# A change to a kernel

A Trainium2 kernel in raw Bass. Each change is traced through the code before it is run; then its result is given, and at the end why.

## The inputs

From the reference program:

~~~python
D_MODEL = 1024
BATCH = 1
SEQ = 256
DEPTH = 4
GRID_W = 64
CTX_LEN = 256
N_MIXERS = 3
N_RWKV = (DEPTH + 2) // 3
N_SSD = (DEPTH + 1) // 3
N_ATTN = DEPTH // 3
NORM_EPS = 1e-6
RW_HEAD = 64
RW_HEADS = D_MODEL // RW_HEAD
RW_DECAY_LORA = 64
RW_A_LORA = 64
RW_GATE_LORA = 128
RW_GN_EPS = 64e-5
SSD_INNER = 2 * D_MODEL
SSD_HEAD = 64
SSD_HEADS = SSD_INNER // SSD_HEAD
SSD_GROUPS = 8
SSD_STATE = 128
SSD_CONV = 3
SSD_CHUNK = 64
SSD_CONV_DIM = SSD_INNER + 2 * SSD_GROUPS * SSD_STATE
SSD_IN_DIM = SSD_INNER + SSD_CONV_DIM + 2 * SSD_HEADS
AT_HEADS = 16
AT_KV_HEADS = 4
AT_HEAD = 64
AT_WINDOW = 128
AT_BLOCK = 128
ROPE_BASE = 10000.0
FFN_DIM = 2816
FFN_CONV = 3
kernel_name = 'hybrid_rwkv_ssd_swa_flow_backbone'
~~~

The reference program's inputs, by name, type and shape:

~~~text
x: float32 [1, 256, 1024]
c: float32 [1, 1024]
ctx: float32 [1, 256, 1024]
c_ctx: float32 [1024]
ada_w: float32 [4, 1024, 6144]
ada_b: float32 [4, 6144]
norm1_g: float32 [4, 1024]
norm2_g: float32 [4, 1024]
ffn_w_in: float32 [4, 1024, 5632]
ffn_conv: float32 [4, 3, 5632]
ffn_w_out: float32 [4, 2816, 1024]
final_g: float32 [1024]
rw_mu: float32 [2, 6, 1024]
rw_wr: float32 [2, 1024, 1024]
rw_wk: float32 [2, 1024, 1024]
rw_wv: float32 [2, 1024, 1024]
rw_wo: float32 [2, 1024, 1024]
rw_w0: float32 [2, 2, 1024]
rw_w1: float32 [2, 2, 1024, 64]
rw_w2: float32 [2, 2, 64, 1024]
rw_a0: float32 [2, 2, 1024]
rw_a1: float32 [2, 2, 1024, 64]
rw_a2: float32 [2, 2, 64, 1024]
rw_g1: float32 [2, 1024, 128]
rw_g2: float32 [2, 128, 1024]
rw_kk: float32 [2, 1024]
rw_ka: float32 [2, 1024]
rw_rk: float32 [2, 16, 64]
rw_ln_g: float32 [2, 1024]
rw_ln_b: float32 [2, 1024]
ssd_w_in: float32 [1, 1024, 6208]
ssd_conv_w: float32 [1, 3, 4096]
ssd_conv_b: float32 [1, 4096]
ssd_dt_bias: float32 [1, 2, 32]
ssd_a_log: float32 [1, 2, 32]
ssd_d: float32 [1, 32]
ssd_norm_g: float32 [1, 2048]
ssd_w_out: float32 [1, 2048, 1024]
at_w_qkv: float32 [1, 1024, 1536]
at_w_o: float32 [1, 1024, 1024]
at_sink: float32 [1, 16]
~~~

## The kernel

This version passes the check below. Parts that the changes do not touch are left out, as marked.

~~~python
from contextlib import ExitStack, contextmanager
import concourse.bass as bass
from concourse import mybir
P = 128
D = 1024
KD = D // P
CTX = 256
SEQ = 256
T = CTX + SEQ
SEG = 256
NCH = T // P
DEPTH = 4
F = 2816
# ... lines 14 to 20 stand in the diff
LOG_W = 0.6065306597126334
MID = 38.8
HEADS = 16
SSD_IN = 6208
INNER = 2048
NEG = -1.0e30
ORDER = [[0, 1, 2, 3], [1, 0, 3, 2]]
# ... lines 28 to 31 left out
CONST = ["ident", "mean", "blk", "cent", "blkmean", "ones", "mask8", "lev8", "lev16", "lev32", "lev64",
# ... lines 33 to 35 left out
class Counts:
# ... lines 37 to 39 left out
    def mark(self, sem, label, n=1):
        name = getname(sem)
        self.now[name] = self.now.get(name, 0) + n
        assert label is None or label not in self.marks, label
        if label is not None:
            self.marks[label] = (name, self.now[name], self.loop_name)
        return n
    def at(self, label, i=None, back=0):
        if self.draft is None:
            return 1
        name, value, loop = self.draft.marks[label]
        if loop is None:
            return value
        step, trips = self.draft.loops[loop][name]
        if i is None:
            return value + (trips - 1) * step
        value -= back * step
        assert value >= 1, (label, value)
        return i * step + value
    def here(self, sem, i=None):
        name = getname(sem)
        value = self.now.get(name, 0)
# ... lines 62 to 65 left out
        step, _ = self.draft.loops[self.loop_name][name]
        return i * step + value
    def end(self, sem, stage):
        self.ends[(getname(sem), stage)] = self.now.get(getname(sem), 0)
    def ended(self, sem, stage):
        return 1 if self.draft is None else self.draft.ends.get((getname(sem), stage), 0)
    @contextmanager
    def loop(self, eng, name, trips):
        before = dict(self.now)
# ... lines 75 to 78 left out
        for sem, v in list(self.now.items()):
            step = v - before.get(sem, 0)
            if step:
                self.loops.setdefault(name, {})[sem] = (step, trips)
                self.now[sem] = before.get(sem, 0) + trips * step
def getname(sem):
    return sem if isinstance(sem, str) else sem.name
def program(nc, a, out, draft, scratch, layers=range(DEPTH), mixers=True, only=range(DEPTH)):
    C = Counts(draft)
    ctx = ExitStack()
    with ctx:
# ... lines 90 to 93 left out
        PS = ctx.enter_context(nc.psum_tensor("PS", [P, 8, 512], F32))
# ... lines 95 to 99 left out
        WORK = sb("WORK", WORK_N)
# ... lines 101 to 104 left out
        MC = sb("MC", 5)
        SC = sb("SC", KD, 2)
        SEGS = (slice(0, SEG), slice(SEG, T))
        def const(name, n=1):
            c = CONST.index(name)
            return K[:, c * P:(c + n) * P]
        pe_done = sem("pe_done")
        w_used = sem("w_used")
        act_done = sem("act_done")
        vec_done = sem("vec_done")
# ... lines 115 to 128 left out
        w2_used = sem("w2_used")
        PROGRESS = (pe_done, w_used, act_done, vec_done, pool_done)
        pe, act, vec, pool, sp = nc.tensor, nc.scalar, nc.vector, nc.gpsimd, nc.sync
        def enter(eng, own, stage):
            for s in PROGRESS:
                if s not in own and C.ended(s, stage) > 0:
                    eng.wait_ge(s, C.ended(s, stage))
        def leave(own, stage):
            for s in own:
                C.end(s, stage)
        def v(ins, label=None, i=None):
            ins.then_inc(vec_done, C.mark(vec_done, label))
            vec.wait_ge(vec_done, C.here(vec_done, i))
        def s(ins, label=None, i=None):
            ins.then_inc(act_done, C.mark(act_done, label))
            act.wait_ge(act_done, C.here(act_done, i))
        def g(ins, label=None, i=None):
            ins.then_inc(pool_done, C.mark(pool_done, label))
            pool.wait_ge(pool_done, C.here(pool_done, i))
        def load_unit(i, label, *parts):
            slot = C.now.get("unit", 0) % 2
            sp.wait_ge(w_used, C.here("unit", i) + 1)
            sp.sem_inc(loads_started, 1)
            C.mark("unit", None)
            for n, (dst, src) in enumerate(parts):
                last = n == len(parts) - 1
                sp.dma_start(dst(WR[:, slot]), src).then_inc(
                    w_loaded[slot], C.mark(w_loaded[slot], label if last else None, 16))
        def rows(w):
            return w.rearrange("(k p) n -> p k n", p=P)
        def unit(w, k0, nk, c0, nc_=P):
            return (lambda slot: slot[:, 0:nk, 0:nc_], w[:, k0:k0 + nk, bass.ds(c0, nc_)])
        def use_unit(i, label, outs, rhs, nk, first, last, m=P):
            slot = C.now.get("w_unit_pe", 0) % 2
            C.mark("w_unit_pe", None)
            pe.wait_ge(w_loaded[slot], C.at(label, i))
            for k in range(nk):
                mm = pe.matmul(outs, WR[:, slot, k, 0:m], rhs(k), start=first and k == 0, stop=last and k == nk - 1)
            mm.then_inc(w_used, C.mark(w_used, label + ".used"))
# ... lines 168 to 188 left out
        def columns(b, c0, n):
            return PV[:, bass.ds(c0 + first_column[b], n)]
        def start_sp():
            sp.dma_start(K[:, :], a["consts"]).then_inc(vec_loaded, C.mark(vec_loaded, "consts", 16))
            for b, parts in enumerate(blocks):
                r = 0
                for n, part in enumerate(parts):
                    sp.dma_start(ST[r:r + part.shape[0], b, :], part).then_inc(
                        vec_loaded, C.mark(vec_loaded, "params" if (b, n) == (16, len(parts) - 1) else None, 16))
                    r += part.shape[0]
            sp.dma_start(XIN[:, 0:2, :], a["ctx"][0].rearrange("(c p) d -> p c d", p=P)).then_inc(
                in_loaded, C.mark(in_loaded, None, 16))
            sp.dma_start(XIN[:, 2:4, :], a["x"][0].rearrange("(c p) d -> p c d", p=P)).then_inc(
# ... lines 202 to 229 left out
        def start_vec():
            vec.memset(MC[:, :], 0.0).then_inc(vec_done, C.mark(vec_done, None, LEAD))
# ... lines 232 to 245 left out
        def ada_sp():
            enter(sp, (), "start")
            w = rows(a["ada_w"][0])
            with C.loop(sp, "ada", 2) as i:
                for q in range(3):
                    sp.wait_ge(*((pe_done, C.at("ada.2", i, 1)) if q == 2 else (vec_done, C.at(f"ada.acc{q}", i, 1))))
                    sp.sem_inc(loads_started, 1)
                    sp.dma_start(ADA[:, q], w[:, :, bass.ds(i * 1536 + q * 512, 512)]).then_inc(
# ... lines 254 to 283 left out
        def mod_rows(l, tile, n, ps, label, i):
            bias = columns(3 * l, tile, n).unsqueeze(2).broadcast_to([P, n, 2])
# ... lines 286 to 304 left out
        def ride_pool(tag, l, i, n, tile):
            pool.wait_ge(vec_done, C.at(f"{tag}.acc", i, 1))
            pool.sem_inc(loads_started, 1)
            pool.dma_start(AW[:, 0:KD * n * P].rearrange("p (k c) -> p k c", k=KD),
                           rows(a["ada_w"][l])[:, :, bass.ds(tile * P, n * P)]).then_inc(
# ... lines 310 to 418 left out
        def taps(dst, src, w0, w2, lo, label=None, i=None):
# ... lines 420 to 497 left out
        def end_sp():
            for c in range(2):
                sp.wait_ge(act_done, C.at(f"o{c}1"))
                sp.dma_start(out[0, c * P:(c + 1) * P, :], OUT[:, c, :]).then_inc(stored, C.mark(stored, None, 16))
            sp.wait_ge(stored, C.here(stored))
# ... lines 503 to 677 left out
        CP = WORK[:, 10368:10384].rearrange("p (k m) -> p k m", k=4)
# ... lines 679 to 708 left out
        def ssd_pe(l, lo):
# ... lines 710 to 718 left out
            with C.loop(pe, "ssd", 8) as i:
# ... lines 720 to 729 left out
                for c in range(NCH):
                    cs = slice(c * P, (c + 1) * P)
# ... lines 732 to 736 left out
                for c in range(NCH):
                    for d in range(2):
                        ch = ORDER[d][c]
                        cs = slice(ch * P, (ch + 1) * P)
                        if c < NCH - 1:
                            if c:
                                pe.wait_ge(vec_done, C.at(f"ssd.st{c - 1}{d}", i))
# ... lines 744 to 761 left out
        def ssd_act(l, lo):
# ... lines 763 to 770 left out
            with C.loop(act, "ssd", 8) as i:
                act.wait_ge(vec_done, C.at("ssd.cp", i))
                act.wait_ge(pe_done, C.at("ssd.ms", i, 1))
                for q in range(4):
                    act.wait_ge(w_used, C.at(f"ssd.w{q}.used", i))
                    s(act.activation(XS[:, q, :], PS[:, q, :], ACT.Identity, scale=CP[:, 1, q:q + 1],
                                     bias=CP[:, 3, q:q + 1]), f"ssd.c{q}", i)
# ... lines 778 to 783 left out
                for q in range(2):
                    act.wait_ge(pe_done, C.at(f"ssd.xt{q}", i))
                    s(act.activation(XT[:, :, q * P:(q + 1) * P], PS[:, 6 + q, :].rearrange("p (c f) -> p c f", c=NCH),
                                     ACT.Copy), f"ssd.xtok{q}", i)
                act.wait_ge(pe_done, C.at("ssd.xt2", i))
                s(act.activation(BT[:, :, :], PS[:, 0, :].rearrange("p (c f) -> p c f", c=NCH), ACT.Copy), "ssd.bt", i)
# ... lines 790 to 799 left out
                s(act.activation(SQG[:, :, :], YT_[:, :, :], ACT.Square), "ssd.sq", i)
                act.wait_ge(pe_done, C.at("ssd.ms", i))
                s(act.activation(RSG, PS[:, 6, :], ACT.Ln, bias=MC[:, 0:1]), None, i)
                s(act.activation(RSG, RSG, ACT.Exp, scale=-0.5), "ssd.rs", i)
            leave((act_done,), f"mix{l}")
        def ssd_vec(l, lo):
            enter(vec, (vec_done,), f"n1{l}")
            Z, E, R, S, S2, Q, DT, AC_ = DTw
            vec.wait_ge(side_loaded[1], C.at("ssd.params"))
            for h in range(2):
                ph = slice(64 * h, 64 * h + 64)
                v(vec.tensor_copy(DCOL[ph, :], DALL[ph, :].rearrange("p (m h) -> p h m", h=2)[:, h, :]))
            vec.wait_ge(w_used, C.at("ssd.wdt.used"))
            v(vec.tensor_scalar(Z, PS[0:64, 0, :], DTB, None, ALU.add), "ssd.z")
            vec.wait_ge(act_done, C.at("ssd.e"))
            v(vec.tensor_scalar(R, E, 2.0, None, ALU.add))
            v(vec.reciprocal(R, R))
            v(vec.tensor_tensor(S, E, R, ALU.mult))
            v(vec.tensor_tensor(S2, S, S, ALU.mult))
            v(vec.tensor_scalar(Q, S2, 1.0 / 15, None, ALU.mult))
            for n in (13, 11, 9, 7, 5, 3):
                v(vec.scalar_tensor_tensor(Q, Q, 1.0 / n, S2, ALU.add, ALU.mult))
            v(vec.scalar_tensor_tensor(Q, Q, 1.0, S, ALU.add, ALU.mult))
            v(vec.tensor_scalar(Z, Z, 0.0, None, ALU.max))
            v(vec.scalar_tensor_tensor(DT, Q, 2.0, Z, ALU.mult, ALU.add))
            vec.wait_ge(act_done, C.at("ssd.a"))
            v(vec.tensor_scalar(ALOG, ALOG, -1.0, None, ALU.mult))
            v(vec.tensor_scalar(S, DT, ALOG, None, ALU.mult))
            for c in range(NCH):
                cs = slice(c * P, (c + 1) * P)
                v(vec.tensor_tensor_scan(AC_[:, cs], const("ones")[0:64, :], S[:, cs], 0.0, ALU.mult, ALU.add))
            b3 = lambda ap: ap[32:64, :].rearrange("p (c t) -> p c t", c=NCH)
            v(vec.tensor_tensor(b3(Q), b3(AC_)[:, :, P - 1:P].broadcast_to([32, NCH, P]), b3(AC_), ALU.subtract))
            v(vec.tensor_tensor(b3(AC_), b3(Q), b3(S), ALU.add), "ssd.acs")
# ... lines 834 to 838 left out
            with C.loop(vec, "ssd", 8) as i:
                v(vec.tensor_copy(CP[:, :, 0:2], cw[:, :, bass.ds(i * 2, 2)]), None, i)
                v(vec.tensor_copy(CP[:, :, 2], cw[:, :, i + 16]), None, i)
                v(vec.tensor_copy(CP[:, :, 3], cw[:, :, i + 24]), None, i)
                for d in range(2):
                    v(vec.tensor_copy(ACG[:, :, d, :], ACST[:, :, bass.ds(i * 4 + 32 * d, 4)]), None, i)
                    v(vec.tensor_copy(DTG[:, :, d, :], DTT[:, :, bass.ds(i * 4 + 32 * d, 4)]), None, i)
                v(vec.tensor_copy(DG, DCOL[:, bass.ds(i * 2, 2)]), None, i)
# ... lines 847 to 851 left out
                for d in range(2):
                    ends = ACB[:, 4 * d:4 * d + 4, :].rearrange("p e (c t) -> p c e t", c=NCH)[:, :, :, END[d]]
                    v(vec.tensor_tensor(TE[:, d, :, :], ends, ACG[:, :, d, :], ALU.subtract),
# ... lines 855 to 858 left out
                for d in range(2):
                    v(vec.tensor_tensor(XDT[:, d, :, :].rearrange("p c (e f) -> p c e f", e=4), xt4,
                                        DTG[:, :, d, :].unsqueeze(3).broadcast_to([P, NCH, 4, 64]), ALU.mult), None, i)
                vec.wait_ge(act_done, C.at("ssd.te", i))
                for d in range(2):
                    v(vec.tensor_tensor(XTE[:, d, :, :].rearrange("p c (e f) -> p c e f", e=4),
                                        XDT[:, d, :, :].rearrange("p c (e f) -> p c e f", e=4),
                                        TE[:, d, :, :].unsqueeze(3).broadcast_to([P, NCH, 4, 64]), ALU.mult), None, i)
                vec.wait_ge(pe_done, C.at("ssd.cb", i))
                for d in range(2):
                    v(vec.tensor_tensor(CBM[:, d, :, :], PS[:, 1, :].rearrange("p (c t) -> p c t", c=NCH),
                                        const(f"gi{d}").unsqueeze(1).broadcast_to([P, NCH, P]), ALU.mult), None, i)
# ... lines 871 to 874 left out
                v(vec.tensor_tensor(FS[:, :, :], FS[:, :, :], XS[:, 3, :].unsqueeze(1).broadcast_to([P, 8, T]),
                                    ALU.mult), "ssd.xte", i)
                def segs(c, d):
                    ch = ORDER[d][c]
                    for e in range(4):
                        v(vec.tensor_scalar(SEGM[:, d, e, :], ACB[:, 4 * d + e, ch * P:(ch + 1) * P],
                                            ACG[:, ch, d, e:e + 1], 0.0, ALU.subtract, ALU.min),
                          f"ssd.sg{c}{d}" if e == 3 else None, i)
                def gather(c, d):
                    ch = ORDER[d][c]
                    cs = slice(ch * P, (ch + 1) * P)
                    if c < NCH - 1:
                        vec.wait_ge(pe_done, C.at(f"ssd.yo{c}{d}", i))
                        if c:
                            v(vec.tensor_tensor(STT_[:, d, :].rearrange("p (e f) -> p e f", e=4),
                                                STT_[:, d, :].rearrange("p (e f) -> p e f", e=4),
                                                CD[:, d, ch, :].unsqueeze(2).broadcast_to([P, 4, 64]), ALU.mult),
                              None, i)
                            v(vec.tensor_tensor(STT_[:, d, :], STT_[:, d, :], PS[:, 4 + d, 0:256], ALU.add),
                              f"ssd.st{c}{d}", i)
                        else:
                            v(vec.tensor_copy(STT_[:, d, :], PS[:, 4 + d, 0:256]), f"ssd.st{c}{d}", i)
# ... lines 897 to 899 left out
                    if c % 2 == 0:
                        v(vec.tensor_copy(YT_[:, :, cs], y), f"ssd.y{c}{d}", i)
                    else:
                        v(vec.tensor_tensor(YT_[:, :, cs], YT_[:, :, cs], y, ALU.add), f"ssd.y{c}{d}", i)
# ... lines 904 to 906 left out
                for n, (c, d) in enumerate(steps):
                    ch = ORDER[d][c]
# ... lines 909 to 911 left out
                    v(vec.tensor_tensor(MM_[:, d, :, :], SEGM[:, d, :, :],
                                        CBM[:, d, ch, :].unsqueeze(1).broadcast_to([P, 4, P]), ALU.mult),
# ... lines 914 to 919 left out
                for m in range(2):
                    v(vec.scalar_tensor_tensor(YT_[:, m, :], XS[:, m, :], DG[:, m:m + 1], YT_[:, m, :], ALU.mult,
                                               ALU.add), None, i)
# ... lines 923 to 933 left out
        def work(n):
            _w[0] += n
            assert _w[0] <= WORK_N
            return WORK[:, _w[0] - n:_w[0]]
        TH, AL, GS = work(512), work(512), work(512)
        W2S, A2S, G2S = work(P), work(P), work(P)
        SD = work(1024).rearrange("p (d t) -> p d t", d=2)
        AD = work(1024).rearrange("p (d t) -> p d t", d=2)
        AR = work(2048).rearrange("p (d n t) -> p d n t", d=2, n=2)
        ARS = work(2048).rearrange("p (d n t) -> p d n t", d=2, n=2)
        PN = work(1024).rearrange("p (d t) -> p d t", d=2)
        KK, KF, BV, YT, BS = (work(512) for _ in range(5))
        KBT = work(1024).rearrange("p (d c f) -> p d c f", d=2, c=NCH)
        BNT = work(1024).rearrange("p (d c f) -> p d c f", d=2, c=NCH)
# ... lines 948 to 954 stand in the diff
            BIG[:, 12288 + 512 * n:12800 + 512 * n] for n in range(16)] + [work(512) for _ in range(6)]
        GM1, GM2 = ([[free.pop(0).rearrange("p (d n t) -> p d n t", d=2, n=2) for h in range(2)] for c in range(NCH)]
                    for _ in range(2))
        XTR = [free.pop(0) for c in range(NCH)]
        NB = [{n: free.pop(0) for n in (0, 2, 3, 4, 5)} for e in range(2)]
# ... lines 960 to 962 left out
        MIXES = (("r", 0), ("k", 2), ("v", 3))
        LORA = (("w", 1), ("a", 4), ("g", 5))
        LEVELS = ("lev8", "lev16", "lev32", "lev64")
        def trip_order(staging):
            first = [("I", 0, 0), ("I", 0, 1), ("T", 0), ("I", 0, 2), ("T", 1)] + [("I", 0, n) for n in range(3, 12)]
# ... lines 968 to 978 stand in the diff
                steps[kind](i, tile, t, *n)
        def rwkv_sp(l):
            j, t, b = l // 3, f"r{l}", f"r{l}b"
            for name, w in (("r", "rw_wr"), ("k", "rw_wk"), ("v", "rw_wv")):
                w = rows(a[w][j])
                with C.loop(sp, t + name, 4) as i:
# ... lines 985 to 990 left out
            enter(sp, (), f"n1{l}")
            w2 = a["rw_w2"][j].rearrange("d r n -> (d r) n")
            a2 = a["rw_a2"][j].rearrange("d r n -> (d r) n")
            def load_w2(label, col):
                sp.dma_start(W2S, w2[:, bass.ds(col, P)]).then_inc(side_loaded[3], C.mark(side_loaded[3], None, 16))
                sp.dma_start(A2S, a2[:, bass.ds(col, P)]).then_inc(side_loaded[3], C.mark(side_loaded[3], label, 16))
            def load_g2(label, col):
                sp.dma_start(G2S, a["rw_g2"][j][:, bass.ds(col, P)]).then_inc(g2_loaded, C.mark(g2_loaded, label, 16))
            load_w2(f"{t}p.s2", 0)
            with C.loop(sp, b, KD - 1) as i:
                sp.wait_ge(pe_done, C.at(f"{b}.gate", i, 1))
                sp.sem_inc(loads_started, 1)
                load_g2(f"{b}.g2", i * P)
                sp.wait_ge(w2_used, C.at(f"{b}.wa", i, 1))
                sp.sem_inc(loads_started, 1)
                load_w2(f"{b}.s2", i * P + P)
            sp.wait_ge(pe_done, C.at(f"{b}.gate"))
            load_g2(f"{t}z.g2", (KD - 1) * P)
            proj_sp(f"mo{l}", a["rw_wo"][j], 1)
        def rwkv_pe(l, lo):
# ... lines 1011 to 1024 left out
            def gram_kk(i, t, c, banks):
                for h in range(2):
                    hs = slice(64 * h, 64 * h + 64)
                    for d in range(2):
                        ch = ORDER[d][c]
                        cs = slice(ch * P, (ch + 1) * P)
                        mm = pe.matmul(PS[:, banks[h], 256 * d:256 * d + 256], AD[hs, d, cs], AR[hs, d, :, cs],
                                       start=True, stop=True)
                mm.then_inc(pe_done, C.mark(pe_done, f"{t}.g1{c}"))
            def gram_rest(i, t, c, banks):
                for h in range(2):
                    hs = slice(64 * h, 64 * h + 64)
                    for d in range(2):
                        ch = ORDER[d][c]
                        cs = slice(ch * P, (ch + 1) * P)
                        mm = pe.matmul(PS[:, 4 + h, d * P:(d + 1) * P], AR[hs, d, 0, cs], AD[hs, d, cs], start=True,
# ... lines 1041 to 1045 left out
                for h in range(2):
                    hs = slice(64 * h, 64 * h + 64)
                    for d in range(2):
                        ch = ORDER[d][c]
                        cs = slice(ch * P, (ch + 1) * P)
                        mm = pe.matmul(PS[:, banks[h], 256 * d:256 * d + 256], SD[hs, d, cs], AR[hs, d, :, cs],
                                       start=True, stop=True)
                mm.then_inc(pe_done, C.mark(pe_done, f"{t}.g2{c}"))
            def four(bank, lhs, rhs):
                for q in range(4):
                    qs = slice(q * P, (q + 1) * P)
                    mm = pe.matmul(PS[:, bank, qs], lhs[:, qs], rhs[:, qs], start=True, stop=True)
                return mm
            def invert(i, tile, t, pair, n):
# ... lines 1060 to 1071 left out
                elif n == 1:
# ... lines 1073 to 1077 left out
                elif n == 2:
# ... lines 1079 to 1083 left out
                elif n == 3:
# ... lines 1085 to 1088 left out
                elif n % 2 == 0:
                    m = (n - 4) // 2
                    for e, c in two:
                        pe.wait_ge(vec_done, C.at(f"{t}.xv{m}{c}", i))
                        x = NB[e][2 + m % 2]
                        for q in range(4):
                            qs = slice(q * P, (q + 1) * P)
                            mm = pe.transpose(PS[:, IB[e][1], qs], x[:, qs], const("ident"))
# ... lines 1097 to 1100 left out
                    m = (n - 5) // 2
                    for e, c in two:
                        pe.wait_ge(vec_done, C.at(f"{t}.yv{m}{c}", i))
                        pe.wait_ge(act_done, C.at(f"{t}.xt{m}{c}", i))
                        mm = four(IB[e][0], *((XTR[c], NB[e][0]) if m < 3 else (NB[e][0], XTR[c])))
                        mm.then_inc(pe_done, C.mark(pe_done, f"{t}.xx{m}{c}"))
# ... lines 1107 to 1118 stand in the diff
                    for h, d, ch, hs in hd:
                        q = 2 * h + d
                        mm = pe.matmul(PS[:, 2, 64 * q:64 * q + 64], XTR[c][:, q * P:(q + 1) * P], WS[:, h, d, :],
                                       start=True, stop=True)
# ... lines 1123 to 1137 stand in the diff
                if n == 0:
                    pe.wait_ge(vec_done, C.at(f"{t}.gm1", i))
                    srcs = ((0, SD[:, 0]), (1, SD[:, 1]), (2, AD[:, 0]), (3, AD[:, 1]))
                else:
                    pe.wait_ge(act_done, C.at(f"{t}.t2e", i))
                    pe.matmul(PS[:, 1, :], const("blk"), BS, start=True, stop=True).then_inc(
                        pe_done, C.mark(pe_done, f"{t}.bs"))
                    srcs = ((0, YT),)
                for bank, src in srcs:
                    for c in range(NCH):
# ... lines 1148 to 1170 stand in the diff
                pe.wait_ge(primed, C.at(f"{t0}b.prod1", i, 1) if staging else C.at(f"{t0}b.prod1"))
# ... lines 1172 to 1177 stand in the diff
                pe.matmul(PS[:, 6, :], const("cent"), YT, start=True, stop=True).then_inc(
                    pe_done, C.mark(pe_done, f"{t}.ce"))
# ... lines 1180 to 1186 stand in the diff
            trip(None, KD - 1, f"{t0}z", False)
            pe.wait_ge(vec_done, C.at(f"{t0}z.out"))
            proj_pe(f"mo{l}", lambda k: RKV[:, 0, k, lo:T], 1, lo)
            leave((pe_done, w_used), f"mix{l}")
        def rwkv_act(l, lo):
            t0 = f"r{l}"
            enter(act, (act_done,), f"n1{l}")
            for n, (name, m) in enumerate(MIXES):
                with C.loop(act, t0 + name, 4) as i:
                    for q in range(2):
                        act.wait_ge(w_used, C.at(f"{t0}.{name}{q}.used", i))
                        s(act.activation(RKV[:, n, i * 2 + q, :], PS[:, q, :], ACT.Copy), f"{t0}.{name}e{q}", i)
            for n, (dst, func) in enumerate(((TH, ACT.Tanh), (AL, ACT.Copy), (GS, ACT.Sigmoid))):
# ... lines 1200 to 1202 left out
            def invert(i, tile, t, pair, n):
                two = [(e, 2 * pair + e) for e in range(2)]
                cp = lambda dst, e, k, label: s(act.activation(dst, PS[:, IB[e][k], :], ACT.Copy), label, i)
                for e, c in two:
# ... lines 1207 to 1209 left out
                    elif n == 2:
                        act.wait_ge(pe_done, C.at(f"{t}.x1{c}", i))
                        cp(NB[e][3], e, 1, f"{t}.d4{c}")
                    elif n >= 4 and n % 2 == 0:
                        m = (n - 4) // 2
                        act.wait_ge(pe_done, C.at(f"{t}.tr{m}{c}", i))
                        cp(XTR[c], e, 1, f"{t}.xt{m}{c}")
# ... lines 1217 to 1223 stand in the diff
                    for bank, dst in enumerate((KBT[:, 0], KBT[:, 1], BNT[:, 0], BNT[:, 1])):
                        act.wait_ge(pe_done, C.at(f"{t}.t0{bank}", i))
                        s(act.activation(dst.rearrange("p c f -> p (c f)"), PS[:, bank, :], ACT.Copy),
                          {1: f"{t}.t2e", 3: f"{t}.t4e"}.get(bank), i)
                else:
                    act.wait_ge(pe_done, C.at(f"{t}.t10", i))
                    s(act.activation(VTK[:, :, :].rearrange("p c f -> p (c f)"), PS[:, 0, :], ACT.Copy),
                      f"{t}.vt", i)
# ... lines 1232 to 1253 stand in the diff
                        ends = ARS[:, d, 1, :].rearrange("p (c t) -> p c t", c=NCH)[:, :, END_R[d]]
                        s(act.activation(PCTS[:, d, :], ends, ACT.Exp, scale=-LOG_W), None, i)
                    act.activation(ARS[:, :, :, :], ARS[:, :, :, :], ACT.Exp, scale=-LOG_W, bias=MC[:, 2:3]).then_inc(
                        staged, C.mark(staged, f"{t}.staged"))
                    act.wait_ge(staged, C.at(f"{t}.staged", i))
            steps = {"I": invert, "C": chunk, "T": turn, "S": stage}
            def trip(i, tile, t, staging):
                act.wait_ge(vec_done, C.at(f"{t0}b.out", i, 1) if staging else C.at(f"{t0}b.out"))
                s(act.activation(YT, RKV[:, 2, tile, :], ACT.Copy), f"{t}.vc", i)
                play(steps, i, tile, t, staging)
                act.wait_ge(pe_done, C.at(f"{t}.gate", i))
                s(act.activation(NB[0][3], PS[:, 3, :], ACT.Copy), f"{t}.ge", i)
                act.wait_ge(pe_done, C.at(f"{t}.ce", i))
                s(act.activation(NB[0][0], PS[:, 6, :], ACT.Square), f"{t}.ysq", i)
# ... lines 1268 to 1274 stand in the diff
            trip(None, KD - 1, f"{t0}z", False)
            leave((act_done,), f"mix{l}")
        def rwkv_pool(l):
            t0 = f"r{l}"
            if l == 0:
# ... lines 1280 to 1283 left out
            def kept(i, c, dst, mask, label):
                for h in range(2):
                    g(pool.tensor_tensor(dst[:, 256 * h:256 * h + 256].rearrange("p (q t) -> p q t", q=2),
                                         GM1[c][h][:, :, 0, :], const(mask).unsqueeze(1).broadcast_to([P, 2, P]),
                                         ALU.mult), label if h else None, i)
            def prime(i, t):
                pool.wait_ge(primed, C.at(f"{t}.kkn", i))
                pool.tensor_tensor(AR[:, :, 0, :], ARS[:, :, 0, :], KK.unsqueeze(1).broadcast_to([P, 2, T]),
# ... lines 1292 to 1312 left out
        def rwkv_vec(l, lo):
# ... lines 1314 to 1318 left out
            v(vec.tensor_tensor(d2[:, :, 1:SEG - 1], h2[:, :, 0:SEG - 2], h2[:, :, 2:SEG], ALU.add))
            v(vec.tensor_copy(d2[:, :, 0:1], h2[:, :, 1:2]))
            v(vec.tensor_copy(d2[:, :, SEG - 1:SEG], h2[:, :, SEG - 2:SEG - 1]))
            v(vec.scalar_tensor_tensor(d2[:, :, :], d2[:, :, :], 0.5, h2[:, :, :], ALU.mult, ALU.subtract))
            last = None
            for name, m in MIXES + LORA:
                if last:
                    vec.wait_ge(w_used, C.at(last))
                for k in range(KD):
                    v(vec.scalar_tensor_tensor(XM[:, k, :], DX[:, k, :], columns(B, 8 * m + k, 1), Hk[:, k, :],
                                               ALU.mult, ALU.add), f"{t0}.mix{m}" if k == KD - 1 else None)
# ... lines 1330 to 1338 left out
            both = lambda ap: ap.unsqueeze(1).broadcast_to([P, 2, T])
            def invert(i, tile, t, pair, n):
# ... lines 1341 to 1343 left out
                if n == 0:
                    for e, c in two:
                        b1, b2 = ((0, 1), (2, 3)) if e == 0 else ((6, 7), (0, 1))
                        vec.wait_ge(pe_done, C.at(f"{t}.g1{c}", i))
                        for h in range(2):
                            v(vec.tensor_tensor(flat(GM1[c][h]), PS[:, b1[h], :], const("gs0", 4), ALU.mult), None, i)
                        vec.wait_ge(pe_done, C.at(f"{t}.gt{c}", i))
                        for h in range(2):
                            v(vec.tensor_tensor(NB[e][0][:, 256 * h:256 * h + 256], PS[:, 4 + h, 0:256],
                                                const("gt0", 2), ALU.mult), f"{t}.ga{c}" if h else None, i)
                        vec.wait_ge(pe_done, C.at(f"{t}.g2{c}", i))
                        for h in range(2):
                            v(vec.tensor_tensor(flat(GM2[c][h]), PS[:, b2[h], :], const("gs0", 4), ALU.mult),
                              f"{t}.gm{c}" if h else None, i)
                for e, c in two:
                    if n == 1:
                        vec.wait_ge(pe_done, C.at(f"{t}.d2{c}", i))
                        v(vec.tensor_copy(NB[e][2], bank(e, 0)), None, i)
                        v(vec.tensor_tensor(quad(NB[e][4]), quad(NB[e][2]),
                                            const("ident").unsqueeze(1).broadcast_to([P, 4, P]), ALU.add),
                          f"{t}.u2{c}", i)
                    elif n == 2:
                        vec.wait_ge(pe_done, C.at(f"{t}.x1{c}", i))
                        v(vec.tensor_tensor(NB[e][0], bank(e, 0), NB[e][4], ALU.add), f"{t}.x1v{c}", i)
                    elif n == 3:
                        vec.wait_ge(pe_done, C.at(f"{t}.x2{c}", i))
                        v(vec.tensor_tensor(NB[e][2], bank(e, 0), NB[e][0], ALU.add), f"{t}.xv0{c}", i)
                    elif n >= 4 and n % 2 == 0:
# ... lines 1372 to 1374 left out
                    elif n >= 5:
                        m = (n - 5) // 2
                        vec.wait_ge(pe_done, C.at(f"{t}.xx{m}{c}", i))
                        if m < 3:
                            v(vec.tensor_tensor(NB[e][2 + (m + 1) % 2], bank(e, 0), NB[e][2 + m % 2], ALU.add),
                              f"{t}.xv{m + 1}{c}", i)
                        else:
                            v(vec.tensor_tensor(XTR[c], bank(e, 0), XTR[c], ALU.add), f"{t}.xf{c}", i)
            def chunk(i, tile, t, c, n):
                if n == 1:
                    vec.wait_ge(pe_done, C.at(f"{t}.u{c}", i))
                    v(vec.tensor_copy(US[:, :, :, :].rearrange("p h d f -> p (h d f)"), PS[:, 2, 0:256]),
# ... lines 1387 to 1411 stand in the diff
                    v(vec.tensor_tensor(BV, RKV[:, 2, tile, :], PS[:, 1, :], ALU.mult), f"{t}.bv", i)
            def stage(i, tile, t, n):
                if n == 0:
                    nxt = tile if t.endswith("p") else tile + 1
                    v(vec.tensor_copy(PCN[:, 0:9], columns(B, 48, 72).rearrange("p (n c) -> p n c", c=8)[:, :, nxt]),
# ... lines 1417 to 1434 stand in the diff
                v(vec.tensor_copy(PCT[:, :, :], PCTS[:, :, :]), None, i)
                vec.tensor_tensor(KK, KK, KF, ALU.mult).then_inc(primed, C.mark(primed, f"{t}.kkn"))
                vec.wait_ge(primed, C.at(f"{t}.kkn", i))
                v(vec.tensor_scalar(SD[:, :, :], AD[:, :, :], PCN[:, 5:6], PCN[:, 9:10], ALU.mult, ALU.add), None, i)
                v(vec.tensor_tensor(AD[:, :, :], AD[:, :, :], both(KK), ALU.mult), None, i)
                v(vec.scalar_tensor_tensor(AD[:, :, :], AD[:, :, :], -1.0, PN[:, :, :], ALU.mult, ALU.mult), None, i)
                vec.tensor_tensor(AR[:, :, 1, :], ARS[:, :, 1, :], both(RKV[:, 0, nxt, :]), ALU.mult).then_inc(
                    primed, C.mark(primed, f"{t}.prod1"))
                v(vec.tensor_tensor(SD[:, :, :], SD[:, :, :], both(RKV[:, 1, nxt, :]), ALU.mult), None, i)
                v(vec.tensor_tensor(BS, SD[:, 0, :], SD[:, 1, :], ALU.add), None, i)
                vec.tensor_tensor(SD[:, :, :], SD[:, :, :], PN[:, :, :], ALU.mult).then_inc(
                    primed, C.mark(primed, f"{t}.prod"))
                v(vec.scalar_tensor_tensor(BS, BS, PCN[:, 6:7], RKV[:, 0, nxt, :], ALU.mult, ALU.mult), None, i)
            def trip(i, tile, t, staging):
                v(vec.tensor_copy(PC, PCN), None, i)
                play(steps, i, tile, t, staging)
                if staging:
                    prime(i, tile + 1, t)
                vec.wait_ge(act_done, C.at(f"{t}.ry", i))
                v(vec.tensor_tensor(YT, NB[0][2], PS[:, 6, :], ALU.mult), None, i)
                v(vec.tensor_scalar(YT, YT, PC[:, 7:8], PC[:, 8:9], ALU.mult, ALU.add), None, i)
                v(vec.tensor_tensor(YT, YT, BV, ALU.add), None, i)
# ... lines 1457 to 1462 stand in the diff
            trip(None, KD - 1, f"{t0}z", False)
            proj_vec(f"mo{l}", l, 1, lo)
            leave((vec_done,), f"mix{l}")
        MIX = {}
        MIX[2] = {'sp': attn_sp, 'pe': attn_pe, 'act': attn_act, 'vec': attn_vec, 'pool': attn_pool}
        MIX[1] = {'sp': ssd_sp, 'pe': ssd_pe, 'act': ssd_act, 'vec': ssd_vec, 'pool': ssd_pool}
        MIX[0] = MIX[3] = {'sp': rwkv_sp, 'pe': rwkv_pe, 'act': rwkv_act, 'vec': rwkv_vec, 'pool': rwkv_pool}
# ... lines 1470 to 1477 left out
        def _(sp):
            start_sp()
            ada_sp()
            for l in layers:
                if mixers and l in MIX:
                    MIX[l]["sp"](l)
# ... lines 1484 to 1486 left out
        def _(pool):
# ... lines 1488 to 1492 left out
        def _(pe):
# ... lines 1494 to 1504 left out
        def _(act):
# ... lines 1506 to 1515 left out
        def _(vec):
# ... lines 1517 to 1530 left out
def shape_constants():
# ... lines 1532 to 1534 left out
    same = lambda n: (r // n == c // n).astype(f)
    level = lambda n: ((r // (2 * n) == c // (2 * n)) & (r // n != c // n)).astype(f)
    m = {"ident": np.eye(P, dtype=f), "mean": np.full((P, P), 1.0 / D, f), "blk": same(64),
         "cent": np.eye(P, dtype=f) - same(64) / 64, "blkmean": same(64) / 64, "ones": np.ones((P, P), f),
# ... lines 1539 to 1555 left out
    dup = [np.zeros((P, P), f) for _ in range(2)]
# ... lines 1557 to 1566 left out
def kernel(**inputs):
# ... lines 1568 to 1571 left out
    consts, attn, _, _ = shape_constants()
# ... lines 1573 to 1585 left out
    _, _, draft = build(None)
    nc, arrays, _ = build(draft)
# ... lines 1588 to 1590 left out
~~~

## The check

Each version is built for the chip and then run in the instruction-level simulator with its race detector on. The run must end, and the outputs must be finite and agree with the reference within bounds. A version can fail by a data race, a semaphore race, a deadlock, NaN or inf, wrong values, a read of memory that it has not written, or a refusal by the build. The simulator fills memory that was never written with NaN and refuses most reads of bytes that still belong to an earlier tile.

## Change 1, to the kernel above

~~~diff
--- before.py
+++ after.py
@@ -14,7 +14,7 @@
 NF = F // P
 NMOD = 6 * D // P
 EPS = 1e-6
-WORK_N = 18272
+WORK_N = 18400
 GN_EPS = 64e-5
 KK_EPS = 1e-12
 LEAD = 256
@@ -948,7 +948,7 @@
         VTK = work(512).rearrange("p (c f) -> p c f", c=NCH)
         WS = work(256).rearrange("p (h d f) -> p h d f", h=2, d=2)
         US = work(256).rearrange("p (h d f) -> p h d f", h=2, d=2)
-        STR = work(128).rearrange("p (d f) -> p d f", d=2)
+        STR = [work(128).rearrange("p (d f) -> p d f", d=2) for _ in range(2)]
         PCT, PCTS = (work(8).rearrange("p (d c) -> p d c", d=2) for _ in range(2))
         PC, PCN = work(10), work(10)
         free = [H[:, 512 * n:512 * n + 512] for n in range(8)] + [
@@ -968,11 +968,11 @@
             chunks01 = [("C", c, n) for c in range(2) for n in range(3)]
             second = [("I", 1, 0), ("I", 1, 1)]
             for n in range(2, 12):
-                second += chunks01[n - 2:n - 1] + [("I", 1, n)]
-            third = [("C", 2, 0), ("C", 2, 1), ("C", 2, 2), ("C", 3, 0), ("C", 3, 1), ("C", 3, 2)]
-            if staging:
-                third = [("S", 0), third[0], ("S", 1), third[1], ("S", 2), third[2], ("S", 3), third[3], third[4],
-                         ("S", 4), third[5]]
+                second += chunks01[n - 2:n - 1]
+                if staging and n < 8:
+                    second += [("S", n - 2)]
+                second += [("I", 1, n)]
+            third = [("C", c, n) for c in (2, 3) for n in range(3)]
             return first + second + third
         def play(steps, i, tile, t, staging):
             for kind, *n in trip_order(staging):
@@ -1107,12 +1107,13 @@
             def chunk(i, tile, t, c, n):
                 hd = [(h, d, ORDER[d][c], slice(64 * h, 64 * h + 64)) for h in range(2) for d in range(2)]
                 if n == 0:
-                    pe.wait_ge(vec_done, C.at(f"{t}." + {0: "gm3", 2: "xf3"}.get(c, f"y{c - 1}"), i))
+                    pe.wait_ge(vec_done, C.at(f"{t}." + {0: "gm3", 2: "xf3"}.get(c, f"st{c - 1}"), i))
                     for h, d, ch, hs in hd:
-                        o = PS[:, h, 64 * d:64 * d + 64]
+                        q = 2 * h + d
+                        o = PS[:, 1, 64 * q:64 * q + 64]
+                        mm = pe.matmul(o, GM2[c][h][:, d, 0, :], VTK[:, ch, hs], start=True, stop=c == 0)
                         if c:
-                            pe.matmul(o, AR[hs, d, 0, ch * P:(ch + 1) * P], STR[hs, d, :], start=True, stop=False)
-                        mm = pe.matmul(o, GM2[c][h][:, d, 0, :], VTK[:, ch, hs], start=c == 0, stop=True)
+                            mm = pe.matmul(o, AR[hs, d, 0, ch * P:(ch + 1) * P], STR[c % 2][hs, d, :], start=False, stop=True)
                     mm.then_inc(pe_done, C.mark(pe_done, f"{t}.w{c}"))
                 elif n == 1:
                     pe.wait_ge(act_done, C.at(f"{t}.ws{c}", i))
@@ -1123,15 +1124,17 @@
                     mm.then_inc(pe_done, C.mark(pe_done, f"{t}.u{c}"))
                 else:
                     pe.wait_ge(vec_done, C.at(f"{t}.us{c}", i))
+                    if c < NCH - 1:
+                        for h, d, ch, hs in hd:
+                            o = PS[hs, 2, 256 + 64 * d:320 + 64 * d]
+                            pe.matmul(o, KBT[:, d, ch, hs], VTK[:, ch, hs], start=True, stop=False)
+                            mm = pe.matmul(o, BNT[:, d, ch, hs], US[:, h, d, :], start=False, stop=True)
+                        mm.then_inc(pe_done, C.mark(pe_done, f"{t}.sp{c}"))
                     for h, d, ch, hs in hd:
-                        if c < NCH - 1:
-                            o = PS[hs, 3, 64 * d:64 * d + 64]
-                            pe.matmul(o, KBT[:, d, ch, hs], VTK[:, ch, hs], start=True, stop=False)
-                            pe.matmul(o, BNT[:, d, ch, hs], US[:, h, d, :], start=False, stop=True)
-                        o = PS[hs, h, d * P:(d + 1) * P]
+                        o = PS[hs, 0, d * P:(d + 1) * P]
                         pe.matmul(o, VTK[:, ch, hs], GM2[c][h][:, d, 1, :], start=True, stop=False)
                         if c:
-                            pe.matmul(o, STR[hs, d, :], AR[hs, d, 1, ch * P:(ch + 1) * P], start=False, stop=False)
+                            pe.matmul(o, STR[c % 2][hs, d, :], AR[hs, d, 1, ch * P:(ch + 1) * P], start=False, stop=False)
                         mm = pe.matmul(o, US[:, h, d, :], GM1[c][h][:, d, 1, :], start=False, stop=True)
                     mm.then_inc(pe_done, C.mark(pe_done, f"{t}.yp{c}"))
             def turn(i, tile, t, n):
@@ -1148,23 +1151,26 @@
                         mm = pe.transpose(PS[:, bank, c * P:(c + 1) * P], src[:, c * P:(c + 1) * P], const("ident"))
                     mm.then_inc(pe_done, C.mark(pe_done, f"{t}.t{n}{bank}"))
             def stage(i, tile, t, n):
+                def low_rank(w, x, d):
+                    ds = slice(64 * d, 64 * d + 64)
+                    return pe.matmul(PS[:, 3, :], w[ds, :], x[ds, :], start=True, stop=True)
                 if n == 0:
                     if not t.endswith("p"):
-                        pe.wait_ge(vec_done, C.at(f"{t}.xf3", i))
+                        pe.wait_ge(vec_done, C.at(f"{t}.gm3", i))
                     pe.wait_ge(side_loaded[3], C.at(f"{t}.s2", i))
-                    for d in range(2):
-                        ds = slice(64 * d, 64 * d + 64)
-                        mm = pe.matmul(PS[:, 4 + d, :], W2S[ds, :], TH[ds, :], start=True, stop=True)
-                    mm.then_inc(pe_done, C.mark(pe_done, f"{t}.pw"))
+                    low_rank(W2S, TH, 0).then_inc(pe_done, C.mark(pe_done, f"{t}.pw0"))
                 elif n == 1:
+                    pe.wait_ge(act_done, C.at(f"{t}.s0", i))
+                    low_rank(W2S, TH, 1).then_inc(pe_done, C.mark(pe_done, f"{t}.pw1"))
+                elif n == 2:
                     pe.wait_ge(act_done, C.at(f"{t}.s1", i))
-                    for d in range(2):
-                        ds = slice(64 * d, 64 * d + 64)
-                        mm = pe.matmul(PS[:, 4 + d, :], A2S[ds, :], AL[ds, :], start=True, stop=True)
-                    mm.then_inc(w2_used, C.mark(w2_used, f"{t}.wa"))
-                elif n == 2:
-                    pe.wait_ge(act_done, C.at(f"{t}.sa", i))
-                    pe.matmul(PS[:, 4, :], const("blk"), KK, start=True, stop=True).then_inc(
+                    low_rank(A2S, AL, 0).then_inc(pe_done, C.mark(pe_done, f"{t}.pa"))
+                elif n == 3:
+                    pe.wait_ge(act_done, C.at(f"{t}.sa0", i))
+                    low_rank(A2S, AL, 1).then_inc(w2_used, C.mark(w2_used, f"{t}.wa"))
+                elif n == 4:
+                    pe.wait_ge(act_done, C.at(f"{t}.sa1", i))
+                    pe.matmul(PS[:, 3, :], const("blk"), KK, start=True, stop=True).then_inc(
                         pe_done, C.mark(pe_done, f"{t}.kks"))
             steps = {"I": invert, "C": chunk, "T": turn, "S": stage}
             def trip(i, tile, t, staging):
@@ -1172,6 +1178,8 @@
                 pe.wait_ge(kk_rows, C.at(f"{t0}b.ar0", i, 1) if staging else C.at(f"{t0}b.ar0"))
                 play(steps, i, tile, t, staging)
                 pe.wait_ge(g2_loaded, C.at(f"{t}.g2", i))
+                if staging:
+                    pe.wait_ge(act_done, C.at(f"{t}.kkl", i))
                 pe.matmul(PS[:, 3, :], G2S, GS, start=True, stop=True).then_inc(
                     pe_done, C.mark(pe_done, f"{t}.gate"))
                 pe.wait_ge(vec_done, C.at(f"{t}.y3", i))
@@ -1180,7 +1188,7 @@
                 pe.wait_ge(act_done, C.at(f"{t}.ysq", i))
                 pe.matmul(PS[:, 7, :], const("blkmean"), NB[0][0], start=True, stop=True).then_inc(
                     pe_done, C.mark(pe_done, f"{t}.post"))
-            for n in range(3):
+            for n in range(5):
                 stage(None, 0, f"{t0}p", n)
             with C.loop(pe, f"{t0}b", KD - 1) as i:
                 trip(i, i, f"{t0}b", True)
@@ -1217,7 +1225,7 @@
             def chunk(i, tile, t, c, n):
                 if n == 0:
                     act.wait_ge(pe_done, C.at(f"{t}.w{c}", i))
-                    s(act.activation(WS[:, :, :, :].rearrange("p h d f -> p h (d f)"), PS[:, 0:2, 0:P], ACT.Copy),
+                    s(act.activation(WS[:, :, :, :].rearrange("p h d f -> p (h d f)"), PS[:, 1, 0:256], ACT.Copy),
                       f"{t}.ws{c}", i)
             def turn(i, tile, t, n):
                 if n == 0:
@@ -1232,22 +1240,17 @@
             def stage(i, tile, t, n):
                 if n == 0:
                     act.wait_ge(vec_done, C.at(f"{t}.kf", i))
-                    s(act.activation(KK, KF, ACT.Square), f"{t}.kk2", i)
-                elif n == 1:
-                    act.wait_ge(pe_done, C.at(f"{t}.pw", i))
-                    for d in range(2):
-                        s(act.activation(SD[:, d, :], PS[:, 4 + d, :], ACT.Sigmoid, bias=PCN[:, d:d + 1]),
-                          f"{t}.s{d}", i)
-                elif n == 2:
-                    act.wait_ge(w2_used, C.at(f"{t}.wa", i))
-                    for d in range(2):
-                        s(act.activation(AD[:, d, :], PS[:, 4 + d, :], ACT.Sigmoid, bias=PCN[:, 2 + d:3 + d]),
-                          f"{t}.sa" if d else None, i)
-                elif n == 3:
+                    s(act.activation(KK, KF, ACT.Square), None, i)
+                if n < 4:
+                    act.wait_ge(*((w2_used, C.at(f"{t}.wa", i)) if n == 3
+                                  else (pe_done, C.at(f"{t}." + ("pw0", "pw1", "pa")[n], i))))
+                    s(act.activation((SD, AD)[n // 2][:, n % 2, :], PS[:, 3, :], ACT.Sigmoid, bias=PCN[:, n:n + 1]),
+                      f"{t}." + ("s0", "s1", "sa0", "sa1")[n], i)
+                elif n == 4:
                     act.wait_ge(pe_done, C.at(f"{t}.kks", i))
-                    s(act.activation(KK, PS[:, 4, :], ACT.Ln, bias=MC[:, 4:5]), None, i)
+                    s(act.activation(KK, PS[:, 3, :], ACT.Ln, bias=MC[:, 4:5]), f"{t}.kkl", i)
                     s(act.activation(KK, KK, ACT.Exp, scale=-0.5), None, i)
-                elif n == 4:
+                elif n == 5:
                     act.wait_ge(vec_done, C.at(f"{t}.sums", i))
                     s(act.activation(PN[:, :, :], ARS[:, :, 1, :], ACT.Exp, scale=LOG_W, bias=MC[:, 3:4]), None, i)
                     for d in range(2):
@@ -1268,7 +1271,7 @@
                 act.wait_ge(pe_done, C.at(f"{t}.post", i))
                 s(act.activation(NB[0][2], PS[:, 7, :], ACT.Ln, bias=MC[:, 1:2]), None, i)
                 s(act.activation(NB[0][2], NB[0][2], ACT.Exp, scale=-0.5), f"{t}.ry", i)
-            for n in range(5):
+            for n in range(6):
                 stage(None, 0, f"{t0}p", n)
             with C.loop(act, f"{t0}b", KD - 1) as i:
                 trip(i, i, f"{t0}b", True)
@@ -1387,25 +1390,25 @@
                       f"{t}.us{c}", i)
                 if n < 2:
                     return
-                vec.wait_ge(pe_done, C.at(f"{t}.yp{c}", i))
                 if c < NCH - 1:
-                    s3 = PS[:, 3, 0:P].rearrange("p (d f) -> p d f", d=2)
+                    vec.wait_ge(pe_done, C.at(f"{t}.sp{c}", i))
+                    s3 = PS[:, 2, 256:384].rearrange("p (d f) -> p d f", d=2)
+                    new = STR[(c + 1) % 2]
                     if c:
-                        v(vec.tensor_tensor(STR[:, :, :], STR[:, :, :], s3, ALU.add), None, i)
+                        v(vec.tensor_tensor(new, STR[c % 2], s3, ALU.add), None, i)
                     for d in range(2):
                         ch = ORDER[d][c]
-                        v(vec.tensor_scalar(STR[:, d, :], STR[:, d, :] if c else s3[:, d, :], PCT[:, d, ch:ch + 1],
-                                            None, ALU.mult), None, i)
-                for h in range(2):
-                    hs = slice(64 * h, 64 * h + 64)
-                    for d in range(2):
-                        ch = ORDER[d][c]
-                        y, ps = YT[hs, ch * P:(ch + 1) * P], PS[hs, h, d * P:(d + 1) * P]
-                        label = f"{t}.y{c}" if (h, d) == (1, 1) else None
-                        if c % 2 == 0:
-                            v(vec.tensor_copy(y, ps), label, i)
-                        else:
-                            v(vec.tensor_tensor(y, y, ps, ALU.add), label, i)
+                        v(vec.tensor_scalar(new[:, d, :], new[:, d, :] if c else s3[:, d, :], PCT[:, d, ch:ch + 1],
+                                            None, ALU.mult), f"{t}.st{c}" if d else None, i)
+                vec.wait_ge(pe_done, C.at(f"{t}.yp{c}", i))
+                for d in range(2):
+                    ch = ORDER[d][c]
+                    y, ps = YT[:, ch * P:(ch + 1) * P], PS[:, 0, d * P:(d + 1) * P]
+                    label = f"{t}.y{c}" if d else None
+                    if c % 2 == 0:
+                        v(vec.tensor_copy(y, ps), label, i)
+                    else:
+                        v(vec.tensor_tensor(y, y, ps, ALU.add), label, i)
             def turn(i, tile, t, n):
                 if n == 1:
                     vec.wait_ge(pe_done, C.at(f"{t}.bs", i))
@@ -1417,18 +1420,21 @@
                       None, i)
                     v(vec.tensor_scalar(PCN[:, 9:10], PCN[:, 5:6], -1.0, 1.0, ALU.mult, ALU.add), None, i)
                     v(vec.tensor_scalar(KF, RKV[:, 1, nxt, :], PCN[:, 4:5], None, ALU.mult), f"{t}.kf", i)
-                elif n == 2:
-                    for d in range(2):
-                        vec.wait_ge(act_done, C.at(f"{t}.s{d}", i))
-                        for c in range(NCH):
-                            cs = slice(c * P, (c + 1) * P)
-                            v(vec.tensor_tensor_scan(ARS[:, d, 1, cs], const("ones"), SD[:, d, cs], 0.0, ALU.mult,
-                                                     ALU.add), None, i)
-                    v(vec.tensor_tensor(ARS[:, 0, 0, :], ARS[:, 0, 1, :], SD[:, 0, :], ALU.subtract), None, i)
-                    c4 = lambda ap: ap.rearrange("p (c t) -> p c t", c=NCH)
-                    v(vec.tensor_tensor(c4(ARS[:, 1, 0, :]), c4(ARS[:, 1, 1, :])[:, :, P - 1:P].broadcast_to([P, NCH, P]),
-                                        c4(ARS[:, 1, 1, :]), ALU.subtract), None, i)
-                    v(vec.tensor_tensor(ARS[:, 1, 1, :], ARS[:, 1, 0, :], SD[:, 1, :], ALU.add), f"{t}.sums", i)
+                elif n in (2, 3):
+                    d = n - 2
+                    vec.wait_ge(act_done, C.at(f"{t}.s{d}", i))
+                    for c in range(NCH):
+                        cs = slice(c * P, (c + 1) * P)
+                        v(vec.tensor_tensor_scan(ARS[:, d, 1, cs], const("ones"), SD[:, d, cs], 0.0, ALU.mult,
+                                                 ALU.add), None, i)
+                    if d == 0:
+                        v(vec.tensor_tensor(ARS[:, 0, 0, :], ARS[:, 0, 1, :], SD[:, 0, :], ALU.subtract), None, i)
+                    else:
+                        c4 = lambda ap: ap.rearrange("p (c t) -> p c t", c=NCH)
+                        v(vec.tensor_tensor(c4(ARS[:, 1, 0, :]),
+                                            c4(ARS[:, 1, 1, :])[:, :, P - 1:P].broadcast_to([P, NCH, P]),
+                                            c4(ARS[:, 1, 1, :]), ALU.subtract), None, i)
+                        v(vec.tensor_tensor(ARS[:, 1, 1, :], ARS[:, 1, 0, :], SD[:, 1, :], ALU.add), f"{t}.sums", i)
             steps = {"I": invert, "C": chunk, "T": turn, "S": stage}
             def prime(i, nxt, t):
                 vec.wait_ge(staged, C.at(f"{t}.staged", i))
@@ -1457,6 +1463,7 @@
                 v(vec.tensor_tensor(RKV[:, 0, tile, :], YT, NB[0][3], ALU.mult), f"{t}.out", i)
             stage(None, 0, f"{t0}p", 0)
             stage(None, 0, f"{t0}p", 2)
+            stage(None, 0, f"{t0}p", 3)
             prime(None, 0, f"{t0}p")
             with C.loop(vec, f"{t0}b", KD - 1) as i:
                 trip(i, i, f"{t0}b", True)
~~~

### Trace

1. The hunks, in order.
- `WORK_N` +128; `STR` becomes two buffers.
- `trip_order`: steps S0..S5 move from `third` into `second`, each after chunk step n-2 and before `("I", 1, n)`.
- PE chunk 0: waits `st{c-1}` in place of `y{c-1}`; output in bank 1, columns 64q; matmul order swapped.
- PE chunk 2: state product to `PS[hs, 2, 256:384]`, mark `sp{c}`; y to `PS[hs, 0, ...]` for both h.
- PE stage: five steps, all into bank 3; S0 waits `gm3`; marks `pw0`, `pw1`, `pa`, `wa`, `kks`.
- PE trip: gate waits `kkl`; prologue of 5 steps.
- ACT: WS read from bank 1; six stage steps writing `SD`, `AD`, `KK`, `PN`, `ARS`.
- Vec chunk: `STR` ping-pong, mark `st{c}`; vec stage split by d; prologue gains step 3.

2. New order of `second` with staging: I10, I11, C00, S0, I12, C01, S1, I13, C02, S2, I14, C10, S3, I15, C11, S4, I16, C12, S5, I17..I1,11, then C2x, C3x.

3. Does staging overwrite `SD`/`AD` before this tile has read them? PE reads them in T0 and in `gram_kk`/`gram_rest`. The vec waits on `g1{c}`, `g2{c}` sit in `invert` n == 0, so those matmuls finish by `gm3` of I10. PE S0 waits `gm3`; ACT writes `SD[:,0]` after `pw0`, and `AD` later still. T0 lies earlier on PE and is covered by `pw0`, since the Trainium skill, "PSUM — Partial Sum Buffer", states that matmuls complete in program order. `AR` is written only in `prime`, after `play`. `KK`, `KF`, `PCN`, `ARS`, `PN`, `PCTS`: the previous readers are the previous trip's `prime` and `PC` copy, all before `kf` on vec. Pool's read of `ARS`/`KK` is behind `ar0`, which PE waits for at trip start; ACT's `KK` write waits `kf`, which follows vec's wait on `g1`. Ordered.

4. Bank 3 in staging. Is it used by the inversion of pair 1? The definition of `IB` is left out. The old code used banks 0 to 3 for chunks 0 and 1 in between I12..I17 and held staging into banks 4, 5 until `xf3`, which fits `IB` within banks 4 to 7. Vec's read of bank 3 in I00 (`b2 = (2, 3)` for e == 0) and in I10 ends at `gm2`, before `gm3`. The chain on bank 3 is `pw0`, `s0`, `pw1`, `s1`, `pa`, `sa0`, `wa`, `sa1`, `kks`, `kkl`, gate; each PE write waits for the ACT read before it. The previous `ge` read precedes `ry` and `out`, and from there the next trip.

5. Deadlock over the interleave? Each wait points to a mark in an earlier step or, across engines, in the same step: ACT S0 needs `kf` (vec S0) and `pw0` (PE S0); vec S2 needs `s0`, vec S3 `s1`, ACT S5 `sums` (vec S3). `s2` is loaded after the previous `gate` and `wa`, both from the earlier trip. SP's `load_g2` comes first and waits only on the previous gate. No cycle.

6. Bank 1 for w. PE C(c,0) writes bank 1 after `st{c-1}`. ACT's read `ws{c-1}` precedes `u{c-1}`, `us{c-1}`, `sp{c-1}`, `st{c-1}`. For c = 2 the wait is `xf3`, after C12 on vec. For c = 0, `gm3` follows vec's read of banks 0, 1. Each q group opens with start and closes before the next opens, so the cleared bits harm no open group. WS layout `(h d f)` matches column 64(2h+d).

7. Bank 0 for y. PE C(c,2) waits `us{c}`, which on vec follows `y{c-1}`. Vec reads bank 0 after `yp{c}`; PE's next writes go to bank 1, and to bank 2 in C(c+1,1). Shape: partitions hs of `PS[:, 0, dP]` map to `YT[hs, ch]`, as before.

8. Bank 2, shared by u (columns 0:256) and the state (256:384). PE writes state after `us{c}`, vec's read of u. Vec reads state after `sp{c}`, while PE writes bank 0. PE's next write to bank 2 is C(c+1,1), after `ws{c+1}`, after `w{c+1}`, after `st{c}` or `xf3`. No overlap of engines on the bank.

9. `STR` ping-pong. c = 0 writes `STR[1]`; c = 1 reads `STR[1]`, writes `STR[0]`; c = 2 reads `STR[0]`, writes `STR[1]`; c = 3 reads `STR[1]`. Vec's write of `new` at chunk c waits `sp{c}`; the last PE reads of that buffer are the chunk c-1 matmuls, earlier in PE order than `sp{c}`, so complete. PE reads `STR[c % 2]` in C(c,2) while vec only reads it. Every buffer is written before its first read.

10. Row tiles. The same skill page warns that two TensorE writes from different row tiles into one bank and quadrant collide, and that software must synchronise them. The row tile follows the operands' start partition. In the old code bank h kept them apart: `o = PS[:, h, ...]` with `AR[hs, ...]`, and the gram matmuls still use `banks[h]`.
New C(c,0), c ≥ 1, all into bank 1, all 128 partitions: q0 GM2 (K = 128), q0 `AR[0:64]` (rows 0 to 63), q1 GM2, q1 `AR[0:64]`, q2 GM2 (K = 128), q2 `AR[64:128]` (rows 64 to 127), and so on. The swapped order leaves a full-array matmul between the row-0 tile and the row-64 tile. The skill's measured collision is for row tiles "of one tiling mode"; a K = 128 matmul occupies all rows. Whether such a matmul in between separates the two tiles in the race detector the Trainium skill does not say. There is no semaphore between q1's `AR` matmul and q2's. In the old code a K = 64 and a K = 128 matmul were already adjacent on one bank, but never two different 64-row tiles.
New C(c,2) into bank 0: h = 0 writes partitions 0:64, h = 1 partitions 64:128, different quadrants; full-K matmuls `US` and `VTK` also lie between the `STR[hs]` matmuls. No shared quadrant.
Stage: `low_rank` d = 0 and d = 1 both write bank 3 from different row tiles, separated by the waits `s0`, `s1`, `sa0`.

11. Semaphores. `w2_used` keeps one mark per trip. `wa` is now reached after `pa` in PE order, so both `W2S` and `A2S` reads are complete when SP reloads. `kkl` is marked only in staging trips and waited only there. In the prologue, bank 3's read `kkl` precedes `staged`, `prime`, and PE's wait on `prod1`. The counts come from the draft. Space grows by 512 bytes per partition; the total cannot be formed from the printed lines.

12. Vec S2 reads `SD[:,0]` after `s0`; `prime` overwrites `SD` after `staged`, which follows `sums`. ACT S5 rewrites `ARS` after `sums`; `PCT` is copied in `prime`, after all chunks.

13. Weighing. Every cross-engine access traced is ordered by a printed wait, and no cycle turned up. The riskiest new access is bank 1 taking writes from row tiles 0 and 64 in C(c,0); what stands between them is the full-array `pe.matmul(o, GM2[c][h][:, d, 0, :], VTK[:, ch, hs], start=True, stop=c == 0)`, with no semaphore. If the detector counts the two tiles as able to overlap, the run should fail as a PSUM conflict at chunk 1 of the first trip; otherwise it should pass. The interposed matmul makes a pass somewhat more likely.

Verdict before the run: it passes the check (chance of passing: 57 in 100).

### Result

The version failed with a data race.

~~~text
PsumBankConflict: PSUM bank conflict (core 0): PE WRITE(PS) and the earlier PE WRITE(PS) both use PSUM bank 1, partitions 0-31, and nothing orders them: the earlier instruction is PE instruction #714 and engine PE is only synchronized with PE instructions through #685. PSUM collision: two Tensor Engine matmuls from different row tiles (stationary operands at SBUF partitions 0 and 64, tiling mode 64x128) write the same PSUM bank quadrant (partitions 0-127 and 0-127) without ordering. The PE array runs different row tiles of one tiling mode concurrently; on trn2 this is NRT error 1004 (PSUM_COLLISION) at 4 or more fp32 columns per matmul and silently wrong sums at 1-2 columns.
Prior Instruction I-2876 :  PE Matmult out=[dt.float32@PS_set+576:[[4096, 128], [1, 64]]] in=[dt.float32@WORK_set+14912:[[18400, 64], [1, 64]], dt.float32@WORK_set+4992:[[18400, 64], [1, 128]]] start_tensor_calc=False stop_tensor_calc=True tile_size=(64, 128) tile_position=(0, 0) 
Current Instruction I-2878 :  PE Matmult out=[dt.float32@PS_set+640:[[4096, 128], [1, 64]]] in=[dt.float32@WORK_set+1192448:[[18400, 64], [1, 64]], dt.float32@WORK_set+1181696:[[18400, 64], [1, 128]]] start_tensor_calc=False stop_tensor_calc=True tile_size=(64, 128) tile_position=(64, 0) 
~~~

## Trying a fix

Step 10 found this: bank 1 offsets 576 and 640 are q1's `AR` matmul at tile (0, 0) and q2's at (64, 0), and PE is synchronized only through #685. Each h needs its own bank. Bank 0 still carries y; bank 2 has columns 384:512 unused.

~~~diff
--- before.py
+++ after.py
@@ -1110,6 +1110,5 @@
                     pe.wait_ge(vec_done, C.at(f"{t}." + {0: "gm3", 2: "xf3"}.get(c, f"st{c - 1}"), i))
                     for h, d, ch, hs in hd:
-                        q = 2 * h + d
-                        o = PS[:, 1, 64 * q:64 * q + 64]
+                        o = PS[:, 1 + h, 384 + 64 * d:448 + 64 * d]
                         mm = pe.matmul(o, GM2[c][h][:, d, 0, :], VTK[:, ch, hs], start=True, stop=c == 0)
                         if c:
@@ -1226,5 +1225,5 @@
                 if n == 0:
                     act.wait_ge(pe_done, C.at(f"{t}.w{c}", i))
-                    s(act.activation(WS[:, :, :, :].rearrange("p h d f -> p (h d f)"), PS[:, 1, 0:256], ACT.Copy),
+                    s(act.activation(WS[:, :, :, :].rearrange("p h d f -> p h (d f)"), PS[:, 1:3, 384:512], ACT.Copy),
                       f"{t}.ws{c}", i)
             def turn(i, tile, t, n):
~~~

Row tile 0 now writes bank 1 and row tile 64 bank 2. Vec's reads of bank 2 end before `st{c-1}`, `xf3` or `gm3`, and `u` writes there only after `ws{c}`. At chunk 0 bank 2 is taken earlier than before; the ACT reads of turn 0 likely precede `gm3` through left-out waits of the gram steps. A second fault in the staging interleave, hidden behind this stop, is the larger risk. Chance of passing: 80 in 100.

The patched version passed the check.

The run confirms that separate banks for the two halves clear the conflict; the patched version was not run on a chip. The patch cures the fault and adds no wait; of the change it takes back only the gathering of both halves of w in bank 1. "Each h needs its own bank" is too strong: a semaphore wait between h = 0 and h = 1 would also serve. "unused" holds within the chunk steps; I00 reads all of `PS[:, b2[h], :]` with `b2 = (2, 3)`. The order against turn 0 rests on a guess at left-out waits.

## Why change 1 failed

Two matmuls from different row tiles of one tiling mode may not write one PSUM bank and quadrant unless software synchronises them; the rule is in the message and in the Trainium skill, "PSUM — Partial Sum Buffer". The detector accepted neither queue order nor the interposed matmul. Before the change, `o = PS[:, h, 64 * d:64 * d + 64]` kept the tiles in separate banks.

The trace in hindsight. Step 10 found the exact pair: "There is no semaphore between q1's `AR` matmul and q2's." Step 13 even placed the failure at chunk 1, then discounted it: "The interposed matmul makes a pass somewhat more likely." It gave weight, unchecked, to the idea that a K = 128 matmul between the two tiles orders them.

The printed code pointed the other way. The old `PS[:, h, ...]` and the gram matmuls' `banks[h]` keep one bank per row tile, and the cited rule asks for synchronisation by software, of which there was none. That called for a verdict of failure.

The trace named no second fault. The bank 0 writes of step 10 (h = 0 and h = 1 on disjoint quadrants) remain in the patched version. Two side remarks of the trace are false, though neither bears on the verdict. Step 11 says that `kkl` is marked only in staging trips, but ACT's prologue `for n in range(6)` runs `stage` step 4 too and marks it under the `p` tag; the wait alone is limited to staging trips. Step 1 says that S0..S5 move out of `third`, but the old `third` held S0 to S4, and the sixth step comes from splitting the old ones.

To carry over. When a change merges PSUM outputs into one bank, check whether matmuls from different row tiles (operands that start at different partitions, here 0 and 64) now write the same bank and quadrant. If the two run in one tiling mode and neither a semaphore wait nor an explicit drain stands between them, count it as a conflict; the detector did not accept queue order with a full-array matmul in between.
